# A change to a kernel

A Trainium2 kernel in Tile. Each change is traced through the code before it is run; then its result is given, and at the end why.

## The inputs

From the reference program:

~~~python
D_MODEL = 1024
BATCH = 1
SEQ = 256
DEPTH = 2
CHUNK = 64
N_MEM = 256
D_MIX = D_MODEL
D_GLA = D_MIX // 2
D_SGU = D_MIX - D_GLA
GLA_HEADS = 4
D_QK = D_GLA // 2
GLA_DK = D_QK // GLA_HEADS
GLA_DV = D_GLA // GLA_HEADS
GATE_RANK = 16
GATE_TEMP = 16.0
SGU_GROUPS = 4
SGU_BLOCK = 128
SGU_CH = D_SGU // SGU_GROUPS
XATTN_HEADS = 4
XATTN_DH = D_MODEL // XATTN_HEADS
N_EXPERTS = 16
N_EXPERT_GROUPS = 4
EXPERTS_PER_GROUP = N_EXPERTS // N_EXPERT_GROUPS
TOP_K = 2
D_EXPERT = D_MODEL // 2
DN_ALPHA = (2.0 * DEPTH) ** 0.25
DN_BETA = (8.0 * DEPTH) ** -0.25
LN_EPS = 1e-5
RMS_EPS = 1e-6
D_IN = 2 * D_QK + 2 * D_GLA + GATE_RANK + 2 * D_SGU
DEPTH_2 = 1
F32 = jnp.float32
EPS = 1e-6
PLE_DIM = 256
A_HEADS = 8
A_HEAD_DIM = 64
A_WIDTH = A_HEADS * A_HEAD_DIM
MOBA_BLOCK = 256
MOBA_TOPK = 3
MOBA_QCHUNK = 16
SSD_D_INNER = D_MODEL
SSD_HEAD_DIM = 64
SSD_HEADS = SSD_D_INNER // SSD_HEAD_DIM
SSD_GROUPS = 2
SSD_D_STATE = 128
SSD_CONV = 4
SSD_CHUNK = 256
MOE_GROUPS = 4
OFF_Q = 0
def setup_inputs(seed=0):
    out = dict(first_inputs(seed))
    for name, value in second_inputs(seed + 1).items():
        if name != "x":
            out[name + "_2"] = value
    return out
def setup_inputs(seed=0):
    import zlib
    import numpy as np
    out = dict(_drawn_inputs(seed))
    spreads = {}
    factors = {'d_skip_2': 5.133,
     'ssd_norm_g_2': 3.056,
     'ffn_norm_g_2': 2.682,
     'b_rg_2': 4.382,
     'b_re_2': 8.0,
     'final_norm_g_2': 2.857}
    for name, (base, spread) in spreads.items():
        noise = np.random.default_rng([zlib.crc32(name.encode()), seed]).standard_normal(out[name].shape)
        drawn = base * np.exp(spread * noise) if base else spread * noise
        out[name] = jnp.asarray(drawn.astype(out[name].dtype))
    for name, factor in factors.items():
        out[name] = (out[name] * factor).astype(out[name].dtype)
    return out
~~~

## The kernel

This version passes the check below. Parts that the changes do not touch are left out, as marked.

~~~python
from contextlib import nullcontext
import concourse.bass as bass
import concourse.tile as tile
from concourse import mybir
F32 = mybir.dt.float32
F32R = mybir.dt.float32r
I32 = mybir.dt.int32
BF16 = mybir.dt.bfloat16
AF = mybir.ActivationFunctionType
OP = mybir.AluOpType
AX = mybir.AxisListType
PSUM = bass.MemoryType.PSUM
T = 256
D = 1024
KT = D // 128
NE = 16
CAP = 64
# ... lines 18 to 42 stand in the diff
        self.cap = cap
        self.fallback = fallback
    def t8(self, name, shape=None, dtype=F32):
        return self.sb.tile(shape or [128, 2, 1024], dtype, tag="t8", name=name, bufs=self.NT8)
    def s2(self, name, shape, dtype=F32):
        return self.sb.tile(shape, dtype, tag="s2", name=name, bufs=6)
    def sm(self, name, shape, dtype=F32, bufs=2):
        return self.sb.tile(shape, dtype, tag=name, name=name, bufs=bufs)
    def const(self, name, shape, dtype=F32):
        return self.sb.tile(shape, dtype, tag="c_" + name, name=name, bufs=1)
# ... lines 53 to 69 stand in the diff
        return self.tt(out, a, b, OP.mult)
    def add(self, out, a, b):
        self.tt(out, a, b, OP.add)
    def stt(self, out, a, s, b, op0, op1, **k):
        return self.nc.vector.scalar_tensor_tensor(out, a, s, b, op0=op0, op1=op1, **k)
    def ts(self, out, a, s1, s2, op0, op1=None):
        if op1 is None:
            return self.nc.vector.tensor_scalar(out, a, s1, None, op0=op0)
        return self.nc.vector.tensor_scalar(out, a, s1, s2, op0=op0, op1=op1)
    def act(self, out, a, f, **k):
        self.nc.scalar.activation(out, a, f, **k)
    def cp(self, out, a):
        return self.nc.scalar.activation(out, a, AF.Copy)
    def rsqrt(self, out, v, eps, scale=1.0):
        n = v.shape[-1]
        self.nc.gpsimd.tensor_scalar(out, v, scale, eps, op0=OP.mult, op1=OP.add)
# ... lines 86 to 90 left out
        self.ident = self.const("ident", [128, 128])
# ... lines 92 to 97 left out
    def setup1(self):
# ... lines 99 to 103 left out
        self.iot = self.const("iot", [128, CAP])
        self.slot = self.const("slot", [128, 1])
# ... lines 106 to 118 left out
        self.ts(self.side, self.half, 16.0, None, OP.mult)
        self.dup = self.const("dup", [128, 128])
        self.i2 = self.dup[:, 0:64]
        for s in range(2):
            self.add(self.dup[:, 64 * s:64 * s + 64], self.ident[:, 0:64], self.ident[:, 64:128])
        nc.gpsimd.iota(self.iot, pattern=[[1, CAP]], base=1, channel_multiplier=0,
                       allow_small_or_imprecise_dtypes=True)
        if self.cap < CAP:
            nc.vector.memset(self.iot[:, self.cap:], -1.0)
        scr = self.s2("scr", [128, 128])
        self.stt(scr[:, 0:64], self.i2, 1.0, self.iot, OP.mult, OP.mult, accum_out=self.slot)
        e = self.s2("e4", [128, 4, 4])
# ... lines 131 to 149 stand in the diff
        raw = self.early.pop(key, None)
        if raw is None:
            raw = self.load(W, k0, segs, nk)
# ... lines 153 to 164 stand in the diff
            if i < split:
                self.ready[key] = self.piece(W, k0, segs, nk)
# ... lines 167 to 184 stand in the diff
        return self.tc.issue_after(ins) if ins else nullcontext()
    def proj(self, x, W, segs, tok=(), feat=(), kt=KT):
        xh, xl = x
        A = {(tt, i): self.acc([128, n]) for i, (c, n) in enumerate(tok) for tt in range(2)}
        Fp = [self.acc([128, 2, T], "facc") for _ in range((len(feat) + 1) // 2)]
        nk = min(kt, 4 if sum(s[1] for s in segs) <= 512 else 2)
        for kh in range(kt // nk):
            w = self.piece(W, kh * nk, segs, nk)
            for tt in range(2):
                for j in range(nk):
                    kk = kh * nk + j
                    f, l = kk == 0, kk == kt - 1
                    sh, sl = xh[:, kk, tt * 128:(tt + 1) * 128], xl[:, kk, tt * 128:(tt + 1) * 128]
                    hi, lo = w[j]
                    for i, (c, n) in enumerate(tok):
                        self.mm(A[tt, i], sh, hi[:, c:c + n], f, False)
# ... lines 201 to 203 left out
            for b, c in enumerate(feat):
                for j in range(nk):
                    kk = kh * nk + j
                    hi, lo = w[j]
# ... lines 208 to 212 left out
    def transpose_split(self, src, kt=KT, name="xT"):
# ... lines 214 to 227 left out
    def layer_norm(self, x, l, i, at_once=False):
# ... lines 229 to 236 left out
        def steps(tt, c, A):
# ... lines 238 to 250 left out
            rs = self.sm("rs", [128, 1])
            if at_once:
# ... lines 253 to 255 left out
                self.act(r[1][:, :, tt * 128:(tt + 1) * 128], x[:, tt, :].rearrange("p (a b) -> p a b", a=KT), AF.Square,
                         scale=0.03125, bias=mv[:, 1:2], accum_out=ss)
# ... lines 258 to 269 left out
    def before_moe(self, x, rw, v, mean, keep, got):
        nc = self.nc
        w, G, B, n = rw
        zT = self.t8("zT", [128, KT, T])
        xs = [self.t8(i, None, F32R) for i in ("xsh", "xsl")]
        lg = self.sm("lg", [128, 40], bufs=1)[:, :2 * n].rearrange("p (t n) -> p t n", t=2)
        sums, q, nm, rs = {}, {}, {}, {}
        def normal(tt, first, copied):
            xt = x[:, tt, :]
            if mean:
                h = xt
                with self.after(first):
                    self.stt(h, xt, nm[tt][:, 0:1], v[:, 0, :], OP.add, OP.mult)
                    self.stt(h, xt, rs[tt], v[:, 1, :], OP.mult, OP.add)
            else:
# ... lines 285 to 293 stand in the diff
        def steps(tt, c, A):
            o = x[:, tt, c * 512:(c + 1) * 512]
            if c == 0:
                sums[tt] = self.sm("zs", [128, 2])
                q[tt] = self.acc([n, 128], "q")
            if mean:
                self.stt(o, o, ALPHA, A, OP.mult, OP.add, accum_out=sums[tt][:, c:c + 1])
            else:
                self.stt(o, A, 0.5, o, OP.mult, OP.add)
            turned, copied = self.turn((zT,), x, tt, c)
            for kk in range(4 * c, 4 * c + 4):
                self.mm(q[tt], w[:, kk, :], zT[:, kk, tt * 128:(tt + 1) * 128], kk == 0, kk == KT - 1)
# ... lines 306 to 309 left out
            rs[tt] = self.sm("rs", [128, 1])
            sq = xs[1][:, tt, :]
            m = first = None
            if mean:
                nm[tt] = m = self.sm("nm", [128, 2])
                self.ts(m[:, 0:1], sums[tt][:, 0:1], sums[tt][:, 1:2], -1.0 / D, OP.add, OP.mult)
                first = self.ts(m[:, 1:2], m[:, 0:1], 0.03125, None, OP.mult).ins
            with self.after(copied):
                self.act(sq, xt, AF.Square, scale=0.03125, bias=m[:, 1:2] if mean else 0.0, accum_out=ss)
            self.rsqrt(rs[tt], ss, 1e-5 if mean else 1e-6)
            if tt == 0:
# ... lines 321 to 337 stand in the diff
        r = self.s2("lnr", [48, 128])
        for i, n in enumerate(("ln_g", "ln_b")):
            self.nc.gpsimd.dma_start(r[24 * i:24 * i + 24], self.a[n][l].rearrange("n (k p) -> (n k) p", p=128))
        p = self.rp([128, 48], "lnp")
        self.nc.tensor.transpose(p, r, self.ident[0:48, 0:48])
        c = self.sm("lnc", [128, 2, 3, KT], bufs=1)
        self.cp(c, p.rearrange("p (a n k) -> p a n k", a=2, n=3))
        return c
    def turn(self, r, x, tt, c, gb=None):
        p = self.rp([128, 4, 128], "trp")
        for j in range(4):
            kk = 4 * c + j
            last = self.nc.tensor.transpose(p[:, j, :], x[:, tt, kk * 128:(kk + 1) * 128], self.ident)
        o = [t[:, 4 * c:4 * c + 4, tt * 128:(tt + 1) * 128] for t in r]
        if gb:
            t = self.s2("t32", [128, 4, 128])
# ... lines 354 to 364 left out
    def rms_norm(self, x, g, out, v=None, tts=(0, 1)):
        if v is None:
            v = self.vec([g])
        for tt in tts:
# ... lines 369 to 371 left out
            rs = self.sm("rs", [128, 1])
# ... lines 373 to 375 left out
    def proj_full(self, x, W, done, meanwhile=None):
        A = {(tt, c): self.acc([128, 512]) for tt in range(2) for c in range(2)}
        last, early = [None] * 5, None
        for k0 in (0, 4):
# ... lines 380 to 402 left out
    def mixer1(self, xT, l, mid=None):
        nc, a = self.nc, self.a
        W = a["w_in"][l]
        ws = self.s2("ws", [128, 4, 128])
# ... lines 407 to 421 left out
        for tt in range(2):
# ... lines 423 to 426 left out
        for tt in range(2):
# ... lines 428 to 430 left out
        for tt in range(2):
# ... lines 432 to 440 left out
        for tt in range(2):
# ... lines 442 to 451 left out
        A, _ = self.proj(xT, W, [(512, 512)], tok=[(0, 512)])
        vr = self.t8("vr")
        for tt in range(2):
            self.cp(vr[:, tt, 0:512], A[tt, 0])
        self.flush()
        A, _ = self.proj(xT, W, [(1024, 512)], tok=[(0, 512)])
        for tt in range(2):
# ... lines 459 to 462 left out
        for i, c0 in enumerate((2064, 1552)):
            A, _ = self.proj(xT, W, [(c0, 512)], tok=[(0, 512)])
            for tt in range(2):
                self.act(uv[:, tt, i * 512:(i + 1) * 512], A[tt, 0], AF.Gelu_apprx_tanh)
            if i == 0:
                for tt in range(2):
# ... lines 469 to 473 left out
                    rs = self.sm("rs4", [128, 4])
                    self.rsqrt(rs, mv[:, :, 1], 1e-5)
                    vv = uv[:, tt, 0:512]
                    for g in range(4):
                        o = uv[:, tt, g * 128:(g + 1) * 128]
                        self.ts(o, o, mv[:, g, 0:1], rs[:, g:g + 1], OP.subtract, OP.mult)
                    self.mul(vv, vv, v2[:, 1, :])
                    self.add(vv, vv, v2[:, 2, :])
        S = self.sb.tile([128, 2, 2, 128], F32, tag="m", name="S", bufs=1)
# ... lines 483 to 489 stand in the diff
                    for pr in range(2):
                        self.mm(pk[:, pr], kd[q0:q0 + 64, tt, pr * 128:(pr + 1) * 128],
                                vr[q0:q0 + 64, tt, pr * 256:(pr + 1) * 256], True, True)
                    for pr in range(2):
                        for s in range(2):
                            b = S[64 * s:64 * s + 64, pr, s, :]
                            if c == 0:
                                nc.vector.tensor_copy(b, pk[64 * s:64 * s + 64, pr, s, :])
                            else:
                                self.stt(b, b, eb[64 * s:64 * s + 64, pr, c:c + 1],
                                         pk[64 * s:64 * s + 64, pr, s, :], OP.mult, OP.add)
                    for pr in range(2):
                        self.mm(po[q0:q0 + 64, pr, :], qT[:, pr, c * 64:(c + 1) * 64],
                                S[:, pr].rearrange("p a b -> p (a b)"), True, True)
                ss = self.sm("ss4", [128, 4])
                sq = self.s2("sq", [128, 4, 128])
# ... lines 506 to 508 left out
                rs = self.sm("rs4", [128, 4])
# ... lines 510 to 521 left out
        for tt in range(2):
# ... lines 523 to 529 left out
    def mem_T(self):
        mem = self.t8("mem")
        self.nc.sync.dma_start(mem, self.a["mem"][0].rearrange("(t p) d -> p t d", p=128))
        return self.transpose_split(mem, name="mT")
    def mem_k(self, mT, l):
        kT = self.t8("kT", [128, 8, T])
        def step(c):
            _, Fp = self.proj(mT, self.a["wk_x"][l], [(c * 512, 512)], feat=[0, 128, 256, 384])
            for i in range(2):
                self.cp(kT[:, 4 * c + 2 * i:4 * c + 2 * i + 2, :], Fp[i])
        return kT, step
    def mem_v(self, mT, l):
        v = self.t8("v")
        def step(c):
            A, _ = self.proj(mT, self.a["wv_x"][l], [(c * 512, 512)], tok=[(0, 512)])
            for tt in range(2):
                self.cp(v[:, tt, c * 512:(c + 1) * 512], A[tt, 0])
        return v, step
    def xattn(self, xT, kv, l, after, meanwhile):
# ... lines 549 to 553 left out
        def query(c):
            _, Fp = self.proj(xT, a["wq_x"][l], [(c * 512, 512)], feat=[0, 128, 256, 384])
# ... lines 556 to 558 left out
        def scores(h):
            with self.urgent("xs"):
                ps = self.rp([128, 2, T], "sc")
# ... lines 562 to 577 left out
        def mix(h, e):
            with self.urgent("xm"):
                pt = self.rp([128, 2, T], "pt")
                for tt in range(2):
                    for mt in range(2):
                        nc.tensor.transpose(pt[:, mt, tt * 128:(tt + 1) * 128],
                                            e[:, tt, mt * 128:(mt + 1) * 128], self.ident)
                pT = self.s2("pT", [128, 2, T])
                self.cp(pT, pt)
                po = self.rp([128, 2, T], "pov")
                for j in range(2):
                    for mt in range(2):
                        f0 = (2 * h + j) * 128
                        self.mm(po[:, j, :], v[:, mt, f0:f0 + 128], pT[:, mt, :], mt == 0, mt == 1)
                self.split(oh[:, 2 * h:2 * h + 2, :], ol[:, 2 * h:2 * h + 2, :], po)
        query(0)
        e0, e1 = scores(0), scores(1)
        query(1)
        mix(0, e0)
        e0 = scores(2)
        mix(1, e1)
# ... lines 599 to 605 stand in the diff
    def router_weights(self, parts, name=None):
        nc = self.nc
        n = sum(p[0].shape[-1] for p in parts)
        w = self.const(name, [128, KT, n]) if name else self.s2("rw", [128, KT, n])
        bias = self.sm("rb%d" % n, [128, n], bufs=1)
        o = 0
        for wp, bp in parts:
            k = wp.shape[-1]
# ... lines 614 to 617 left out
    def fold(self, rw, g, b=None):
        nc = self.nc
        w, bias, n = rw
        gw = self.sm("gw", [128, KT, 20], bufs=1)[:, :, :n]
# ... lines 622 to 643 left out
        self.nc.vector.tensor_reduce(r, c, axis=AX.X, op=OP.add)
# ... lines 645 to 648 left out
        self.nc.vector.tensor_reduce(m, v, axis=AX.X, op=OP.max)
# ... lines 650 to 652 left out
    def route1(self, lg):
# ... lines 654 to 661 left out
        gr = self.rank4(gsc, 2, "gr")
# ... lines 663 to 676 left out
    def route2(self, lg):
# ... lines 678 to 680 left out
        self.ts(gs, rk[:, :, 0, :], 0.0, None, OP.is_equal)
        sel = self.sm("sel", [128, 2, 16], BF16)
        for tt in range(2):
            self.stt(sel[:, tt, :].rearrange("p (g e) -> p g e", e=4), rk[:, tt, 1:5, :], 2.0,
                     gs[:, tt, :, None].to_broadcast([128, 4, 4]), OP.is_lt, OP.mult)
        def weights():
# ... lines 687 to 689 left out
            self.nc.vector.tensor_reduce(pw, e[:, :, 0:4], axis=AX.X, op=OP.add)
            gate = self.sm("gate", [128, 2, 16], bufs=1)
            self.mul(gate, sel, e[:, :, 4:20])
            den = self.sm("den", [128, 2])
            self.nc.vector.tensor_reduce(den, gate, axis=AX.X, op=OP.add)
            self.mul(den, den, pw)
            self.nc.vector.reciprocal(den, den)
# ... lines 697 to 704 stand in the diff
        self.mm(pp[:, 0, :], self.upb, sel[:, 0, :], True, True)
        self.mm(pp[:, 1, :], self.oneb, sel[:, 0, :], True, False)
        self.mm(pp[:, 1, :], self.upb, sel[:, 1, :], False, True)
        pos = self.sm("pos", [128, 2, 16], bufs=1)
# ... lines 709 to 736 stand in the diff
        over = None
        if self.fallback:
            pp = self.rp([128, 16], "cnt")
            for tt in range(2):
                self.mm(pp, self.oneb, sel[:, tt, :], tt == 0, tt == 1)
            cm = self.sm("cm", [128, 1])
            nc.vector.tensor_reduce(cm, pp, axis=AX.X, op=OP.max)
            flag = self.sm("flag", [128, 1], I32)
            go = self.sm("go", [128, 2, 16], bufs=1)
# ... lines 746 to 752 stand in the diff
            g2 = gate.rearrange("p t (e i) -> p t e i", i=2)
            self.split(gp[:, :, :, 0, :], gp[:, :, :, 1, :], g2)
            pg = self.rp([128, 8, 2, 2], "pg")
            for e in range(8):
                for tt in range(2):
                    self.mm(pg[:, e], Dm[:, tt, 2 * e:2 * e + 2, :].rearrange("p e s -> p (e s)"),
                            gp[:, tt, e].rearrange("p i j -> p (i j)"), tt == 0, tt == 1)
# ... lines 760 to 847 stand in the diff
    def overflow(self, over, Y, source, Wg, Wu, Wd):
        if over is None:
            return
        nc, tc = self.nc, self.tc
        flag, go = over
        rv = nc.values_load(flag[0:1, 0:1], min_val=0, max_val=1)
        with tc.If(rv > 0):
            xt = source() if callable(source) else source
            xT = self.t8("fxT", [128, KT, T])
            for k2 in range(KT // 2):
                p = self.rp([128, 2, T], "ftp")
                for j in range(2):
                    for tt in range(2):
                        kk = 2 * k2 + j
                        nc.tensor.transpose(p[:, j, tt * 128:(tt + 1) * 128],
                                            xt[:, tt, kk * 128:(kk + 1) * 128], self.ident)
                self.cp(xT[:, 2 * k2:2 * k2 + 2, :], p)
            room, turn = self.t8("fw", [128, 4, 512]), 0
            with tc.For_i(0, NE) as e:
# ... lines 867 to 869 left out
                for i, W in enumerate((Wg, Wu)):
                    A = [self.rp([128, 512], "facc") for _ in range(2)]
# ... lines 872 to 910 left out
        self.hv = self.const("hv", [128, 3, 16])
# ... lines 912 to 924 left out
        po = []
        sm = self.sm("asm", [128, 2, 8], bufs=1)
# ... lines 927 to 989 left out
        Y = []
        def heads(h0, n):
            c = h0 // 8
            if h0 % 8 == 0:
                Y[:] = [self.acc([128, 8, 64], "ssy") for _ in range(2)]
            for h in range(h0, h0 + n):
                with self.urgent("sc"):
                    p = self.rp([128, 256], "csr")
                    for tt in range(2):
                        nc.tensor.transpose(p[:, tt * 128:(tt + 1) * 128],
                                            cs[:, tt, h:h + 1].to_broadcast([128, 128]), self.ident)
                with self.urgent("se"):
                    e = self.s2("se", [128, 384])
                    for o, r, k in ((e[:, 0:256], p, cs[:, 0, h:h + 1]),
                                    (e[:, 256:384], p[:, 128:256], cs[:, 1, h:h + 1])):
                        if h % 2:
                            self.ts(o, r, k, 0.0, OP.subtract, OP.min)
                        else:
                            self.act(o, r, AF.Relu, scale=-1.0, bias=k)
                    self.act(e, e, AF.Exp, scale=1.0 if h % 2 else -1.0)
                    self.stt(e[:, 0:256], e[:, 0:256], dt[:, 0, h:h + 1], cb[c][:, 0:256], OP.mult, OP.mult)
                    self.stt(e[:, 256:384], e[:, 256:384], dt[:, 1, h:h + 1], cb[c][:, 256:384], OP.mult, OP.mult)
                x0, x1 = (xs[:, i, h * 64:(h + 1) * 64] for i in range(2))
                with self.urgent("sy"):
                    self.mm(Y[0][:, h % 8, :], e[:, 0:128], x0, True, True)
                    self.mm(Y[1][:, h % 8, :], e[:, 128:256], x0, True, False)
                    self.mm(Y[1][:, h % 8, :], e[:, 256:384], x1, False, True)
            if (h0 + n) % 8:
                return
            for tt in range(2):
                o = u[:, tt, c * 512:(c + 1) * 512]
                self.mul(o.rearrange("p (h d) -> p h d", h=8),
                         xs[:, tt, c * 512:(c + 1) * 512].rearrange("p (h d) -> p h d", h=8),
                         self.hv[:, 2, 8 * c:8 * c + 8, None].to_broadcast([128, 8, 64]))
                self.add(o, o, Y[tt].rearrange("p h d -> p (h d)"))
                self.mul(o, o, zs[:, tt, c * 512:(c + 1) * 512])
                ss = self.sm("ss", [128, 1])
                sq = self.s2("ssq", [128, 512])
                self.act(sq, o, AF.Square, accum_out=ss)
                rs = self.sm("rs", [128, 1])
                self.rsqrt(rs, ss, 1e-6, 1.0 / 512.0)
                self.stt(o, o, rs, v[:, 0, c * 512:(c + 1) * 512], OP.mult, OP.mult)
        return u, heads
    def mixer2(self, x, hT, after, meanwhile):
        nc, a = self.nc, self.a
        W = a["w_in_2"][0]
        A, _ = self.proj(hT, W, [(1024, 512)], tok=[(0, 512)])
        va = self.t8("va", [128, 3, 512])
        qk = self.t8("qk", [128, 8, T])
        v, rows = va[:, 0:2, :], va[:, 2, 0:T]
        self.flush()
        rx = self.sm("rsx", [128, 4], bufs=1)
        rs, half = ([rx[:, i + tt:i + tt + 1] for tt in range(2)] for i in (0, 2))
        for tt in range(2):
# ... lines 1044 to 1048 left out
        for tt in range(2):
# ... lines 1050 to 1053 left out
        for tt in range(2):
# ... lines 1055 to 1061 left out
        def conv(i):
            _, Fp = self.proj(hT, W, [(2560 + i * 512, 512)], feat=[0, 128, 256, 384])
# ... lines 1064 to 1085 left out
        A, _ = self.proj(hT, W, [(1536, 512), (4096, 16)], tok=[(0, 512), (512, 16)])
        dt = self.sm("dt", [128, 2, 16], bufs=1)
        dn = self.s2("dn", [128, 2, 16])
        for tt in range(2):
            self.stt(dt[:, tt, :], A[tt, 1], rs[tt], self.hv[:, 0, :], OP.mult, OP.add)
            self.act(zs[:, tt, 0:512], A[tt, 0], AF.Silu, scale=rs[tt])
        xs = self.t8("xs")
        for k2 in range(4):
            for tt in range(2):
                p = self.rp([128, 2, 128], "xsp")
                for j in range(2):
                    nc.tensor.transpose(p[:, j, :], xc[:, 2 * k2 + j, tt * 128:(tt + 1) * 128], self.ident)
                nc.vector.tensor_copy(xs[:, tt, k2 * 256:(k2 + 1) * 256], p.rearrange("p a b -> p (a b)"))
        self.stt(dn, dt, -1.0, dt, OP.mult, OP.min)
        self.act(dn, dn, AF.Exp)
        self.act(dn, dn, AF.Ln, bias=1.0)
        self.stt(dt, dt, 0.0, dn, OP.max, OP.add)
        A, _ = self.proj(hT, W, [(2048, 512)], tok=[(0, 512)])
        for tt in range(2):
            self.act(zs[:, tt, 512:1024], A[tt, 0], AF.Silu, scale=rs[tt])
        ga = self.t8("ga")
        gb = self.t8("gb")
        def gates(g, c0, c):
            A, _ = self.proj(hT, W, [(c0 + c * 512, 512)], tok=[(0, 512)])
            for tt in range(2):
# ... lines 1111 to 1121 stand in the diff
                o = ga[:, tt, c * 512:(c + 1) * 512]
                self.stt(o, o, 1.0, A[tt, 0], OP.add, OP.mult)
        uT = self.transpose_split(u, name="uT")
        for c in range(2):
            A, _ = self.proj(uT, a["w_out_b_2"][0], [(c * 512, 512)], tok=[(0, 512)])
            for tt in range(2):
                o = gb[:, tt, c * 512:(c + 1) * 512]
                self.stt(o, o, 1.0, A[tt, 0], OP.add, OP.mult)
                self.add(o, o, ga[:, tt, c * 512:(c + 1) * 512])
        gT = self.transpose_split(gb, name="gT")
        self.proj_full(gT, a["w_out_2"][0], after(), meanwhile)
    def ple_load(self):
        o = self.t8("ple")
# ... lines 1135 to 1137 left out
    def ple_turn(self, o):
        pt = o[:, 0, 0:512].rearrange("p (t d) -> p t d", t=2)
        t = self.t8("pT", [128, 2, 2, T], F32R)
        hi, lo = t[:, 0], t[:, 1]
# ... lines 1142 to 1147 left out
    def ple_proj(self, hi, lo, o):
        for c in range(2):
            w = self.piece(self.a["w_ple_proj_2"][0], 0, [(c * 512, 512)], 2)
            ps = [self.rp([128, 512], "plp") for _ in range(2)]
# ... lines 1152 to 1159 left out
    def tail(self, x, Y, ple):
# ... lines 1161 to 1163 left out
        for tt in range(2):
# ... lines 1165 to 1181 left out
        self.NRAW, self.NHL, self.NT8, self.GR = self.bufs
        with tc.tile_pool(name="sb", bufs=1) as self.sb, \
                tc.tile_pool(name="ps", bufs=1, space=PSUM) as self.ps:
# ... lines 1185 to 1188 left out
    def body(self, upto):
        nc, a = self.nc, self.a
        x = self.const("x", [128, 2, D])
        for tt in range(2):
# ... lines 1193 to 1197 left out
        for l in range(self.layers):
            def mid():
                nonlocal mT
                mT = self.mem_T()
            mT = None
# ... lines 1203 to 1206 left out
            if l == 0:
                k, ks = self.mem_k(mT, l)
                v, vs = self.mem_v(mT, l)
# ... lines 1210 to 1220 left out
            vs(1)
# ... lines 1222 to 1225 left out
            got = []
            def after():
                return self.before_moe(x, rw, v_, True, None, got)
            self.xattn(xT0, (k, v), l, after, lambda: self.preload(l, a["w_gate"][l], a["w_up"][l], a["w_down"][l]))
            if upto == ("x2", l):
                return x
            def fill(where):
                nonlocal k, v, vs
                if where == "next":
# ... lines 1235 to 1264 stand in the diff
            part, xT = self.layer_norm(x, l, 2, l + self.ao > 1)
            for tt in range(2):
                for c in range(2):
                    part(tt, c, Y[tt, c])
            if upto == ("x3", l):
                self.flush()
                return x
        got = []
        def after():
            rw = self.router_weights([(a["w_rg_2"][0], a["b_rg_2"][0]), (a["w_re_2"][0], a["b_re_2"][0])])
            rw = self.fold(rw, self.cw[:, 60:68])
            v = self.vec([a["ffn_norm_g_2"][0]])
            return self.before_moe(x, rw, v, False, self.t8("h2"), got)
        self.mixer2(x, xT, after, lambda: self.preload(2, a["w_gate_2"][0], a["w_up_2"][0], a["w_down_2"][0]))
        if upto == "m2":
            return x
        def hidden():
            return self.rms_norm(x, a["ffn_norm_g_2"][0], self.t8("h2"))
        ple = None
        def fill(where):
# ... lines 1285 to 1295 stand in the diff
_INS = ['x', 'mem', 'w_in', 'w_a2', 'b_a', 'gla_norm_g', 'w_s', 'b_s', 'sgu_ln_g', 'sgu_ln_b', 'w_out',
        'wq_x', 'wk_x', 'wv_x', 'wo_x', 'w_router', 'b_router', 'w_gate', 'w_up', 'w_down', 'ln_g', 'ln_b',
        'p_2', 'mix_norm_g_2', 'w_in_2', 'conv_w_2', 'conv_b_2', 'dt_bias_2', 'a_log_2', 'd_skip_2',
        'ssd_norm_g_2', 'w_out_a_2', 'w_out_b_2', 'w_out_2', 'ffn_norm_g_2', 'w_rg_2', 'b_rg_2', 'w_re_2',
        'b_re_2', 'w_gate_2', 'w_up_2', 'w_down_2', 'w_ple_proj_2', 'w_ple_gate_2', 'final_norm_g_2']
def kernel(**inputs):
# ... lines 1302 to 1307 left out
    arrays, aps = {}, {}
    for name in _INS:
        a = _np.ascontiguousarray(inputs[name])
        arrays[f"in_{name}_dram"] = a
        aps[name] = nc.dram_tensor(f"in_{name}_dram", a.shape, _mybir.dt.from_np(a.dtype),
# ... lines 1313 to 1318 left out
~~~

## The check

Each version is built for the chip and then run in the instruction-level simulator with its race detector on. The run must end, and the outputs must be finite and agree with the reference within bounds. A version can fail by a data race, a semaphore race, a deadlock, NaN or inf, wrong values, a read of memory that it has not written, or a refusal by the build. The simulator fills memory that was never written with NaN and refuses most reads of bytes that still belong to an earlier tile. Tile gives a tile its slot at its first write; tiles of one tag take their slots in the order in which the code first writes them, while other ready work may be reordered; a deadlock over slots is found when the kernel is built. The race detector takes semaphore waits and drains, with what follows from them, as order. Queue order serves between TensorE's matmuls and transposes, except in the row-tile case below; on another engine it does not order a compute instruction's write after an earlier compute instruction's read, whatever the distance. It also counts as data races, when nothing orders them, two engines on one PSUM bank and 32-partition quadrant, reads included; two matmuls from different row tiles of one tiling mode into one bank and quadrant; and two Pool instructions in which different Q7 cores both read or both write the same 16 partitions, the cores being counted from each operand's start partition. A wait on an engine's compute instruction covers its earlier compute instructions. Most reads of SBUF or PSUM bytes last written under another tensor's name are refused, padding included.

## Change 1, to the kernel above

~~~diff
--- before.py
+++ after.py
@@ -18,25 +18,17 @@
 ALPHA = 4.0 ** 0.25
 NEG = -1.0e30
 class Net:
-    def __init__(self, tc, aps, cap=CAP, fallback=True, layers=2, bufs=(7, 6, 9, 2), HEAD=2, flex=((7, 0), (7, 4), (7, 4)), native=(), first=(2, 2, 2), whole=((0,) * 6,) * 3, late=2, n1=0, gus=2, xgd=(), hp=("ln", "xm"), ao=1, so=1, plat=12, an=((2, 4), (3, 5), 3)):
+    def __init__(self, tc, aps, cap=CAP, fallback=True, layers=2, bufs=(7, 6, 9, 2), flex=(0, 4, 2), late=2,
+                 hp=("ln", "xm"), ao=1, plat=6, an=((2, 4), (3, 5), 3)):
         self.hp = hp
         self.ao = ao
         self.plat = plat
         self.an = an
-        self.ssdorder = ([0, 4, -1, 8, 12, -1, -1, -1], [0, -1, 4, -1, 8, -1, 12, -1], [-1, 0, -1, 4, -1, 8, -1, 12], [0, -1, 4, 8, -1, 12, -1, -1], [0, 4, -1, 8, -1, 12, -1, -1])[so]
-        self.xgd = xgd
-        self.gus = gus
-        self.n1 = n1
         self.late = late
-        self.whole = whole
-        self.first = first
-        self.native = native
         self.flex = flex
         self.early = {}
         self.ready = {}
         self.due = []
-        self.hold = None, None
-        self.HEAD = HEAD
         self.bufs = bufs
         self.layers = layers
         self.tc, self.nc, self.a = tc, tc.nc, aps
@@ -53,17 +45,9 @@
     def acc(self, shape, name="acc"):
         return self.ps.tile(shape, F32, tag="y", name=name, bufs=4)
     def rp(self, shape, name="rp"):
-        return self.ps.tile(shape, F32, tag="r", name=name, bufs=3)
-    def gp(self, shape, name="gp"):
-        return self.ps.tile(shape, F32, tag="g", name=name, bufs=1)
+        return self.ps.tile(shape, F32, tag="r", name=name, bufs=4)
     def mm(self, out, l, r, start, stop):
         return self.nc.tensor.matmul(out, lhsT=l, rhs=r, start=start, stop=stop, skip_group_check=True)
-    def mm2(self, out, l, w, start, stop):
-        if w[1] is None:
-            self.mm(out, l.bitcast(F32), w[0], start, stop)
-        else:
-            self.mm(out, l, w[0], start, False)
-            self.mm(out, l, w[1], False, stop)
     def tt(self, out, a, b, op):
         return self.nc.vector.tensor_tensor(out, a, b, op=op)
     def mul(self, out, a, b):
@@ -131,19 +115,16 @@
         nc.gpsimd.iota(e, pattern=[[-1, 4], [1, 4]], base=0, channel_multiplier=0,
                        allow_small_or_imprecise_dtypes=True)
         self.ts(self.tri4, e, 0.0, None, OP.is_lt)
-    def load(self, W, k0, segs, nk=4, flex=False):
+    def load(self, W, k0, segs, nk=4):
         n = sum(s[1] for s in segs)
-        if flex:
-            raw = self.t8("raw", [128, nk, n])
-        else:
-            raw = self.sb.tile([128, nk, n], F32, tag="raw", name="raw", bufs=self.NRAW)
+        raw = self.sb.tile([128, nk, n], F32, tag="raw", name="raw", bufs=self.NRAW)
         o = 0
         for c0, w in segs:
             self.tc.keep_in_program_order(self.nc.sync.dma_start(
                 raw[:, :, o:o + w], W[k0 * 128:(k0 + nk) * 128, c0:c0 + w].rearrange("(k p) f -> p k f", p=128)))
             o += w
         return raw
-    def piece(self, W, k0, segs, nk=4, whole=0):
+    def piece(self, W, k0, segs, nk=4):
         key = W.tensor.name, W.offset, k0, segs[0][0]
         if key in self.ready:
             return self.ready.pop(key)
@@ -153,12 +134,11 @@
         n = raw.shape[-1]
         gr = self.GR if n <= 512 else 1
         out = []
-        for j in range(0, nk - whole, gr):
-            hi = self.sb.tile([128, gr, n], F32R, tag="hi", name="whi", bufs=self.NHL)
-            lo = self.sb.tile([128, gr, n], F32R, tag="lo", name="wlo", bufs=self.NHL)
-            self.split(hi, lo, raw[:, j:j + gr])
-            out += [(hi[:, i], lo[:, i]) for i in range(gr)]
-        return out + [(raw[:, j], None) for j in range(nk - whole, nk)]
+        for j in range(0, nk, gr):
+            hl = self.sb.tile([128, 2, gr, n], F32R, tag="hl", name="whl", bufs=self.NHL)
+            self.split(hl[:, 0], hl[:, 1], raw[:, j:j + gr])
+            out += [(hl[:, 0, i], hl[:, 1, i]) for i in range(gr)]
+        return out
     def ahead(self, split, items):
         for i, (W, k0, segs, nk) in enumerate(items):
             key = W.tensor.name, W.offset, k0, segs[0][0]
@@ -167,18 +147,32 @@
             else:
                 self.early[key] = self.load(W, k0, segs, nk)
     def preload(self, i, Wg, Wu, Wd):
-        r, n = self.flex[i]
-        todo = [(W[e], k0, 0) for e in range(2) for W in (Wg, Wu) for k0 in (0, 4)]
-        todo += [(Wd[0], 0, 0), (Wd[0], 0, 512)]
-        for m, (W, k0, c0) in enumerate(todo[:r + n]):
-            self.early[W.tensor.name, W.offset, k0, c0] = self.load(W, k0, [(c0, 512)], flex=m >= r)
-        for W, k0, c0 in todo[:self.first[i]]:
-            self.ready[W.tensor.name, W.offset, k0, c0] = self.piece(W, k0, [(c0, 512)])
+        n = self.flex[i]
+        self.rooms = ["raw"] * self.NRAW + ["t8"] * n + ["hl"] * self.NHL
+        self.loaded = 0
+        todo = [(w, e, h) for p in range(2) for w in (0, 1) for h in range(2) for e in (2 * p, 2 * p + 1)]
+        self.experts = {}
+        for key in todo[:self.NRAW + n]:
+            self.experts[key] = self.expert_load((Wg, Wu, Wd), *key)
+    def expert_load(self, W, w, e, h):
+        if self.loaded < len(self.rooms):
+            room = self.rooms[self.loaded]
+        else:
+            m = (self.loaded - len(self.rooms)) % (self.NRAW + self.NHL)
+            room = "raw" if m < self.NRAW else "hl"
+        self.loaded += 1
+        k, f = (8, 512) if w < 2 else (4, 1024)
+        n = {"raw": self.NRAW, "hl": self.NHL, "t8": self.NT8}[room]
+        raw = self.sb.tile([128, k // 2, f], F32, tag=room, name="we", bufs=n)
+        self.tc.keep_in_program_order(self.nc.sync.dma_start(
+            raw, W[w][e].rearrange("(p k) f -> p k f", k=k)[:, h * (k // 2):(h + 1) * (k // 2), :]))
+        return raw
+    def expert(self, W, w, e, h):
+        key = w, e, h
+        return self.experts.pop(key) if key in self.experts else self.expert_load(W, w, e, h)
     def split(self, hi, lo, src):
-        with self.after(self.hold[0]):
-            self.cp(hi, src)
-        with self.after(self.hold[1]):
-            return self.tt(lo, src, hi.bitcast(F32), OP.subtract)
+        self.cp(hi, src)
+        return self.tt(lo, src, hi.bitcast(F32), OP.subtract)
     def urgent(self, what):
         return self.tc.high_priority() if what in self.hp else nullcontext()
     def after(self, ins):
@@ -285,9 +279,11 @@
                 h = keep[:, tt, :]
                 with self.after(first):
                     self.stt(h, xt, rs[tt], v[:, 0, :], OP.mult, OP.mult)
+            hv = h.rearrange("p (j k) -> p k j", k=KT)
+            o = [i[:, tt, :].rearrange("p (k j) -> p k j", k=KT) for i in xs]
             with self.after(copied):
-                self.cp(xs[0][:, tt, :], h)
-            self.tt(xs[1][:, tt, :], h, xs[0][:, tt, :].bitcast(F32), OP.subtract)
+                self.cp(o[0], hv)
+            self.tt(o[1], hv, o[0].bitcast(F32), OP.subtract)
         def part(tt, c, A):
             with self.urgent("bm"):
                 return steps(tt, c, A)
@@ -321,17 +317,16 @@
                 return turned
             for t in range(2):
                 qs = self.s2("qs", [n, 128])
-                last = self.cp(qs, q[t]).ins
+                self.cp(qs, q[t])
                 p = self.rp([128, n], "lgp")
                 nc.tensor.transpose(p, qs, self.ident[0:n, 0:n])
                 if mean:
                     g = self.sm("lgt", [128, n])
                     self.stt(g, G, nm[t][:, 0:1], p, OP.mult, OP.add)
                     p = g
-                last2 = self.stt(lg[:, t, :], p, rs[t], B, OP.mult, OP.add)
+                self.stt(lg[:, t, :], p, rs[t], B, OP.mult, OP.add)
             normal(0, first, copied)
-            normal(1, last2.ins if self.n1 else first, None)
-            got.append(last)
+            normal(1, first, None)
         got.extend((lg, xs))
         return part
     def norm_cols(self, l):
@@ -483,7 +478,7 @@
         nc.vector.memset(S, 0.0)
         with self.urgent("gla"):
             for tt in range(2):
-                po = self.gp([128, 2, 256], "po")
+                po = self.rp([128, 2, 256], "po")
                 for ch in range(2):
                     c, q0 = 2 * tt + ch, 64 * ch
                     pk = self.rp([128, 2, 2, 128], "pk")
@@ -599,7 +594,7 @@
         e1 = scores(3)
         mix(2, e0)
         mix(3, e1)
-        if l == 0 and self.HEAD:
+        if l == 0:
             self.mT1 = self.mem_T()
         self.flush()
         self.proj_full((oh, ol), a["wo_x"][l], after(), meanwhile)
@@ -697,8 +692,9 @@
             self.mul(gate, gate, den[:, :, None].to_broadcast([128, 2, 16]))
             return gate
         return sel, weights
-    def moe(self, lg, xs, held, route, Wg, Wu, Wd, fill, source):
+    def moe(self, lg, xs, route, Wg, Wu, Wd, fill, source):
         nc = self.nc
+        W = Wg, Wu, Wd
         with self.urgent("rt"):
             sel, weights = route(lg)
         pp = self.rp([128, 2, 16], "pp")
@@ -709,28 +705,28 @@
         self.stt(pos, pp, 1.0, sel, OP.add, OP.mult)
         Dm = self.t8("Dm", [128, 2, 16, 64], F32R)
         def slots(e, n):
-            return self.tt(Dm[:, :, e:e + n, :], self.iot[:, None, None, :].to_broadcast([128, 2, n, 64]),
+            self.tt(Dm[:, :, e:e + n, :], self.iot[:, None, None, :].to_broadcast([128, 2, n, 64]),
                     pos[:, :, e:e + n, None].to_broadcast([128, 2, n, 64]), OP.is_equal)
-        XG, DT, H = {}, {}, {}
-        def gather(e, ks, bank):
+        XG = {}
+        def gather(e, ks):
             if e >= NE:
                 return
             if e not in XG:
-                XG[e] = [self.t8("XG", [128, 4, 4, 128], F32R) for _ in range(2)]
+                XG[e] = self.t8("XG", [128, KT, 4, 64])
             with self.urgent("ga"):
-                for kk in ks:
-                    p = bank([128, 2, 4, 64], "gath")
-                    for tt in range(2):
+                for k in ks:
+                    p = self.rp([128, 2, 4, 64], "gath")
+                    for kk in (k, k + 1):
                         for i in range(2):
-                            self.mm(p[:, i], xs[i][:, tt, kk * 128:(kk + 1) * 128], Dm[:, tt, e:e + 4, :],
-                                    tt == 0 and i == 0, tt == 1)
-                    o = XG[e][kk // 4][:, :, kk % 4, :].rearrange("p e (i s) -> p i e s", i=2)
-                    if bank == self.rp and kk in self.xgd:
-                        nc.vector.tensor_copy(o, p)
+                            for tt in range(2):
+                                self.mm(p[:, kk - k], xs[i][:, tt, kk * 128:(kk + 1) * 128], Dm[:, tt, e:e + 4, :],
+                                        tt == 0 and i == 0, tt == 1 and i == 1)
+                    if k % 4:
+                        nc.vector.tensor_copy(XG[e][:, k:k + 2], p)
                     else:
-                        self.cp(o, p)
-        first = slots(0, 4).ins
-        gather(0, range(KT), self.rp)
+                        self.cp(XG[e][:, k:k + 2], p)
+        slots(0, 4)
+        gather(0, (0, 2, 4, 6))
         slots(4, 4)
         slots(8, 8)
         gate = weights()
@@ -746,7 +742,7 @@
             self.stt(go, pos, float(self.cap), gate, OP.is_gt, OP.mult)
             over = (flag, go)
         fill("head")
-        gsl = self.sm("gsl", [128, 16])
+        gsl = self.sm("gsl", [128, 8])
         Y = {(tt, c): self.acc([128, 512], "ysum") for tt in range(2) for c in range(2)}
         def slot_gates():
             gp = self.sm("gparts", [128, 2, 8, 2, 2], F32R, bufs=1)
@@ -760,88 +756,84 @@
             gd = self.sm("gd", [128, 8, 2])
             nc.vector.tensor_reduce(gd, pg.rearrange("p e i j -> p e j i"), axis=AX.X, op=OP.add)
             self.mul(gd, gd, self.side[:, None, :].to_broadcast([128, 8, 2]))
-            pg = self.rp([128, 16], "pg")
-            self.mm(pg, self.dup, gd.rearrange("p a b -> p (a b)"), True, True)
-            nc.vector.tensor_copy(gsl, pg)
-        turns = {}
-        def whole(e):
-            i = turns[e] = turns.get(e, -1) + 1
-            return self.whole[0 if e == 0 else 1 if e == 1 else 2][i]
-        S = {}
-        def up(e, i):
+            nc.vector.tensor_reduce(gsl, gd, axis=AX.X, op=OP.add)
+        def up(i, w):
             p = self.rp([128, 512], "gu")
-            for kh in range(2):
-                for j, w in enumerate(self.piece((Wg, Wu)[i][e], kh * 4, [(0, 512)], whole=whole(e))):
-                    kk = kh * 4 + j
-                    self.mm2(p, XG[e // 4 * 4][kk // 4][:, e % 4, kk % 4, :], w, kk == 0, kk == KT - 1)
-            S[e, i] = self.s2("gus", [128, 512])
-            return self.cp(S[e, i], p).ins
-        def middle(e):
-            with self.urgent("mid"):
-                pt = self.rp([128, 2, 4, 64], "gut")
-                for i in range(2):
-                    s = S.pop((e, i))
-                    for f in range(4):
-                        self.mm(pt[:, i, f, :], s[:, f * 128:(f + 1) * 128], self.i2, True, True)
-                sg = self.s2("sg", [128, 4, 64])
-                self.act(sg, pt[:, 0], AF.Silu)
-                m = self.mul(sg, sg, pt[:, 1]).ins
-                H[e] = self.s2("hh", [128, 4, 128], F32R)
-                self.split(H[e][:, :, 0:64], H[e][:, :, 64:128], sg)
-            return m
-        def rows(e):
+            g = XG[i // 2 * 4]
+            for h in range(2):
+                ws = [self.expert(W, w, 2 * i + s, h) for s in range(2)]
+                for j in range(4):
+                    kk = 4 * h + j
+                    for s in range(2):
+                        self.mm(p[64 * s:64 * s + 64], g[:, kk, 2 * (i % 2) + s, :], ws[s][:, j, :],
+                                kk == 0, kk == KT - 1)
+            return p
+        H, DT = {}, {}
+        def middle(pg, pu):
+            t = self.t8("mid", [128, 3, 512])
+            sg, h = t[:, 0], t[:, 1].rearrange("p (j q) -> p j q", j=4)
+            self.act(sg, pg, AF.Silu)
+            self.mul(h.rearrange("p j q -> p q j"), sg.rearrange("p (q j) -> p q j", j=4),
+                     pu.rearrange("p (q j) -> p q j", j=4))
+            return h, t[:, 2].rearrange("p (j q) -> p j q", j=4)
+        def turned(i, h):
+            pt = self.rp([128, 4, 128], "gut")
+            for j in range(4):
+                nc.tensor.transpose(pt[:, j, :], h[0][:, j, :], self.ident)
+            H[i] = h[1]
+            self.cp(H[i], pt)
+        def rows(i):
             with self.urgent("rows"):
                 p = self.rp([128, 2, T], "dtp")
-                for i in range(2):
+                for s in range(2):
                     for tt in range(2):
-                        nc.tensor.transpose(p[:, i, tt * 128:(tt + 1) * 128],
-                                            pos[:, tt, e + i:e + i + 1].to_broadcast([128, 128]), self.ident)
-                t = self.s2("DT", [128, 2, T], F32R)
-                self.ts(t, p, self.slot, None, OP.is_equal)
-                DT[e], DT[e + 1] = t[:, 0], t[:, 1]
-        def down(e):
-            h = H.pop(e)
-            for c in range(2):
-                p = self.rp([128, 512], "dn")
-                for f, w in enumerate(self.piece(Wd[e], 0, [(c * 512, 512)], whole=whole(e))):
-                    self.mm2(p, h[:, f, :], w, f == 0, f == 3)
-                if c in self.native:
-                    dn = self.s2("dh", [128, 512])
-                    self.act(dn, p, AF.Copy, scale=gsl[:, e:e + 1])
-                    for tt in range(2):
-                        self.mm(Y[tt, c], DT[e][:, tt * 128:(tt + 1) * 128].bitcast(F32), dn, e == 0, e == NE - 1)
-                    continue
-                with self.urgent("dn"):
+                        nc.tensor.transpose(p[:, s, tt * 128:(tt + 1) * 128],
+                                            pos[:, tt, 2 * i + s:2 * i + s + 1].to_broadcast([128, 128]), self.ident)
+                DT[i] = self.s2("DT", [128, T], F32R)
+                for s in range(2):
+                    h = slice(64 * s, 64 * s + 64)
+                    self.ts(DT[i][h], p[h, s], self.slot[h], None, OP.is_equal)
+        def down(i):
+            h = H.pop(i)
+            ps = [self.rp([128, 512], "dn") for _ in range(2)]
+            for jh in range(2):
+                ws = [self.expert(W, 2, 2 * i + s, jh) for s in range(2)]
+                for j in range(2):
+                    f = 2 * jh + j
+                    for c in range(2):
+                        for s in range(2):
+                            self.mm(ps[c][64 * s:64 * s + 64], h[:, f, 64 * s:64 * s + 64],
+                                    ws[s][:, j, c * 512:(c + 1) * 512], f == 0, f == 3)
+            return ps
+        def spread(i, ps):
+            with self.urgent("dn"):
+                for c, p in enumerate(ps):
                     dh = self.s2("dh", [128, 512], F32R)
                     dl = self.s2("dl", [128, 512], F32R)
-                    self.act(dh, p, AF.Copy, scale=gsl[:, e:e + 1])
-                    self.stt(dl, p, gsl[:, e:e + 1], dh.bitcast(F32), OP.mult, OP.subtract)
+                    self.act(dh, p, AF.Copy, scale=gsl[:, i:i + 1])
+                    self.stt(dl, p, gsl[:, i:i + 1], dh.bitcast(F32), OP.mult, OP.subtract)
                     for tt in range(2):
-                        d = DT[e][:, tt * 128:(tt + 1) * 128]
-                        self.mm(Y[tt, c], d, dh, e == 0, False)
-                        self.mm(Y[tt, c], d, dl, False, e == NE - 1)
-        m = [held, held]
-        for e in range(NE):
-            self.hold = (m[1], first) if e == 0 else (m[1] if self.gus & 1 else None, None)
-            m[0] = up(e, 0)
-            self.hold = (None, first) if e == 0 else (None, None)
-            m[1] = up(e, 1)
-            self.hold = None, None
-            middle(e)
-            if e == NE - 2 and over:
+                        d = DT[i][:, tt * 128:(tt + 1) * 128]
+                        self.mm(Y[tt, c], d, dh, i == 0, False)
+                        self.mm(Y[tt, c], d, dl, False, i == NE // 2 - 1)
+        for i in range(NE // 2):
+            pg = up(i, 0)
+            gather(i // 2 * 4 + 4, (4 * (i % 2),))
+            pu = up(i, 1)
+            h = middle(pg, pu)
+            gather(i // 2 * 4 + 4, (4 * (i % 2) + 2,))
+            if i == 0:
+                slot_gates()
+            if i == NE // 2 - 1 and over:
                 self.tc.keep_in_program_order(
                     nc.vector.tensor_scalar(flag, cm, float(self.cap), None, op0=OP.is_gt))
-            gather(e // 4 * 4 + 4, range(2 * (e % 4), 2 * (e % 4) + 2), self.gp)
-            if e == 1:
-                slot_gates()
-            fill(e)
-            if e % 2:
-                rows(e - 1)
-            if e:
-                self.hold = (m[0] if self.gus & 2 else None), None
-                down(e - 1)
-        self.hold = None, None
-        down(NE - 1)
+            rows(i)
+            fill(i)
+            ps = down(i - 1) if i else None
+            turned(i, h)
+            if i:
+                spread(i - 1, ps)
+        spread(i, down(i))
         fill("next")
         self.overflow(over, Y, source, Wg, Wu, Wd)
         return Y
@@ -1111,11 +1103,11 @@
                 self.act(g[:, tt, c * 512:(c + 1) * 512], A[tt, 0], AF.Tanh, scale=half[tt])
         u, heads = self.ssd(xs, bc, zs, dt)
         todo = [(ga, 4112, 0), (ga, 4112, 1), (gb, 5136, 0), (gb, 5136, 1)]
-        for w in self.ssdorder:
+        for w in [0, -1, 4, -1, 8, -1, 12, -1]:
             if w < 0:
                 gates(*todo.pop(0))
             else:
-                heads(*w)if isinstance(w,tuple) else heads(w, 4)
+                heads(w, 4)
         for c in range(2):
             A, _ = self.proj(oT, a["w_out_a_2"][0], [(c * 512, 512)], tok=[(0, 512)], kt=4)
             for tt in range(2):
@@ -1235,30 +1227,18 @@
                     if l + 1 < self.layers:
                         W, V = a["w_in"][l + 1], a["wv_x"][1]
                         items = [(V, 0, [(0, 512)], 4), (V, 4, [(0, 512)], 4)]
-                        if self.HEAD == 1:
-                            items = [(a["wk_x"][1], k0, [(512, 512)], 4) for k0 in (0, 4)] + items
                         self.ahead(self.an[0][0], (items + [(W, k0, [(0, 512), (1536, 16)], 2) for k0 in (0, 2, 4, 6)])[:self.an[0][1]])
                     else:
                         W = a["w_in_2"][0]
                         self.ahead(self.an[1][0], [(W, k0, [(c0, 512)], 4) for c0 in (1024, 0, 512) for k0 in (0, 4)][:self.an[1][1]])
                 if l:
                     return
-                if where == "head" and self.HEAD:
-                    mT = self.mT1
-                    k, ks = self.mem_k(mT, 1)
+                if where == "head":
+                    k, ks = self.mem_k(self.mT1, 1)
                     ks(0)
-                    if self.HEAD > 1:
-                        ks(1)
-                    self.ks = ks
-                if where == "tail" and self.HEAD < 3:
-                    mT = self.mem_T()
-                    if self.HEAD == 0:
-                        k, ks = self.mem_k(mT, 1)
-                        ks(0)
-                        ks(1)
-                    if self.HEAD == 1:
-                        self.ks(1)
-                    v, vs = self.mem_v(mT, 1)
+                    ks(1)
+                if where == "tail":
+                    v, vs = self.mem_v(self.mem_T(), 1)
                     vs(0)
             Y = self.moe(*got, self.route1, a["w_gate"][l], a["w_up"][l], a["w_down"][l], fill, x)
             fill("tail")
@@ -1285,11 +1265,11 @@
             nonlocal ple
             if where == "head":
                 ple = self.ple_load()
-            if where == 1:
+            if where == 0:
                 ple = self.ple_turn(ple) + (ple,)
             if where == self.plat:
                 self.ple_proj(*ple)
-            elif where == "next":
+            if where == "next":
                 self.ahead(self.an[2], [(a["w_ple_gate_2"][0], k0, [(c0, 512)], 4) for k0 in (0, 4) for c0 in (0, 512)])
         Y = self.moe(*got, self.route2, a["w_gate_2"][0], a["w_up_2"][0], a["w_down_2"][0], fill, hidden)
         return self.tail(x, Y, ple[2])
~~~

### Trace

1. The hunks, in order.
- `__init__`: options removed; `flex=(0, 4, 2)`, `plat=6`.
- `rp`: tag "r" goes from 3 to 4 banks; tag "g" and `mm2` are removed.
- `load`/`piece`: tags "hi" and "lo" merge into "hl", `[128, 2, gr, n]`, 6 slots.
- `preload`/`expert_load`: fp32 expert weights land in "raw", "t8" or "hl", rows read as `(p k)`; `split` loses its holds.
- `normal`: `xs` is written with permuted features.
- `before_moe`: `got` holds only `lg, xs`.
- `po` moves to "r"; the `HEAD` test is dropped.
- `moe`: `held` is removed; `gather` sums hi and lo; `gsl` is `[128, 8]`; experts run in pairs on partitions 0:64 and 64:128.
- The SSD order, the `fill` branches and the ple trigger points become fixed.

2. Space. PSUM: "y" 4 + "r" 4 = 8 banks; `gath` is 2·4·64·4 = 2048 bytes, one bank. SBUF: "hl" is 2·2·512·4 = 8192 bytes × 6, equal to the old 2 × 6 × 4096. Expert tiles `[128,4,512]` and `[128,2,1024]` are 8192 bytes, `XG` 8192, `mid` 6144. No SBUF tag grows.

3. Arguments. `moe(*got, route, Wg, Wu, Wd, fill, source)` gets two items from `got.extend((lg, xs))`, matching the new signature. The removed `self.after(...)` holds were issue hints; the data edges of `split` remain.

4. Does the feature permutation match? `o[p,k,j] = h[p, j*8+k]`, so block `kk` of `xs` puts feature `8j+kk` on partition j of `XG`. The weight view `"(p k) f -> p k f", k=8` puts row `8p+k` on partition p, and `ws[s][:, j]` in half h is k = 4h+j = kk. They agree. In `middle`, `h[p,j,q] = sg[p,4q+j]*pu[p,4q+j]`; the transpose puts feature `4q+j` on partition q. `Wd` with k=4 has row `4p+k`, and f = 2jh+j selects it. Both contractions pair like with like.

5. Do start flags clear a live group? The Trainium skill, "PSUM — Partial Sum Buffer", states that a first matmul clears the written-bits of the whole bank on the quadrants it writes, and that groups in different quadrants are independent. In `gather`, all four matmuls of `kk = k` precede the start of `k + 1`; the data stays and nothing adds to it afterwards. In `up`, s=0 writes quadrants 0 and 1, s=1 writes 2 and 3, each starting at `kk == 0`. `down` does the same on two banks with `f == 0`. All operands span 128 partitions, so these are column tiles, not row tiles.

6. Gather coverage. `gather(0, (0, 2, 4, 6))` fills `XG[0]`. Trip 0 writes k=0 and 2 of `XG[4]`, trip 1 writes k=4 and 6, and trip 2 is the first reader, `XG[2 // 2 * 4]`. Trips 6 and 7 ask for e=16 and return. Expert `2i+s` sits at index `2*(i%2)+s`: trip 3, s=1 gives expert 7 = 4+3.

7. Gates and scatter. `gd[p,e,j]` is masked by `side`; the sum over j leaves, on partition p, the gate of expert `2e + p//64` at slot `p%64`, if `side` is the half mask that the old `dup` sum also needs. The lines that fill `half` are left out; the factor 16.0 passes once through either form. `DT[i][h]` compares `pos` of expert `2i+s` with `slot[h]`, which is `p%64 + 1`; both halves are written before `spread`. `gsl` is written at `i == 0`, first read in `spread(0)` on trip 1. `Y` starts at `i == 0` and `spread(i, down(i))` closes pair 7. Empty slots hold zeros, so `Silu` gives 0.

8. Two engines on one bank? `pg` is read by ScalarE alone and `pu` by VectorE alone. In `spread` both read `p`, but `dl` takes `dh.bitcast(F32)`, so it waits for the activation. Each `gath` tile has a single reader. The VectorE operations take one PSUM tensor each, and `DT[i][h]`, `p[h, s]`, `slot[h]` share a start partition.

9. Slots of "r". A trip writes `gu`, `gath`, `gu`, then `middle` frees both `gu`; `gath`, `dtp` and the `plp` of trip 6 have readers traced directly after them; `dn` ×2 plus `gut` hold three. The peak stays under 4. In the GLA loop `po` holds one and `pk` rotates in the other three.

10. Slots of "raw" in layer 0. `preload` fills all 7 with `todo[0:7]` and no longer splits two of them. `fill("head")` then traces four "raw" loads of `wk_x` before `up(0, 0)`. Is this a cycle? The first load needs a slot that `up(0, 0)` frees. That group needs `XG[0]`, `todo[0:4]` and the tile `gu`; the earlier "r" tiles `pp`, `gath`, `cnt` do not depend on `mem_k`, whose `proj` uses `self.acc`, tag "y". So `up(0, 0)` is ready work that may move ahead, and it frees four slots. `kT` precedes `XG[4]` in "t8" and needs only those loads. Key `(1,1,1)` goes to "hl" after the eight `whl` tiles, which drain through the `facc` matmuls. The chain has no loop. Where `proj_full` calls `meanwhile` relative to its own loads is left out.

11. Later expert loads rotate over 7 "raw" and 6 "hl" slots; each pair `ws` is read by the matmuls right after it. With n=4 the preloaded keys 8 to 10 are `(0,2,0)`, `(0,3,0)`, `(0,2,1)`, popped in `up(1, 0)`. Every preloaded key is consumed.

12. Slots of "t8", 9 in all, by the printed tiles. Layer 1: `xs` 2, weights 4, `Dm`, `XG[0]`, `XG[4]` = 9; `mid` needs one more, and `up(0, 1)`, which it depends on, frees key 7. Layer 0: `xs` 2, `mT1` 2, `Dm`, `XG[0]`, `kT`, `XG[4]`, `mid` = 9, and `mT1` goes after `ks(1)`. Last block, trip 2: `xs` 2, `Dm`, `ple`, `pT`, `XG[4]`, `XG[8]`, two `mid` = 9, since `h2` is released after `normal` and the earlier `mid` after `down(0)`. The counts are tight but fit. "s2" holds two `DT` and up to four `dh`/`dl`, which is 6.

13. Names and first writes. `we` is written whole by its DMA before any read, whichever tag it uses. `mid[:, 0]`, `[:, 1]`, `[:, 2]` are written by the activation, the multiply and `self.cp(H[i], pt)` ahead of their readers. `ple_turn` at trip 0 precedes `ple_proj` at trip 6.

14. Weighing. Layouts, flags, bank sharing and first writes all close on printed lines. The riskiest new access is the `wk_x` load in `fill("head")` with all seven "raw" slots held; it is closed by `Fp = [self.acc(...)]` in `proj`, which leaves `up(0, 0)` free to run first. A slot deadlock from an unprinted "t8" tile ranks as the main remaining possibility. The version is expected to pass.

Verdict before the run: it passes the check (chance of passing: 77 in 100).

### Result

The version passed the check. It also gave the right result on a Trainium2 chip.

## Why change 1 passed

A near version deadlocked:

~~~text
DeadlockException: Deadlock detected!
Tile we_9133 (needed by I-9134, InstDMACopy from kernel.py::167) is waiting for a slot of tag 'hl' of pool 'sb' (bufs=6); all of that tag's slots are held by we_8982, we_9003, we_9005, we_9015, we_9017, we_9050.
Tile mid_8914 (needed by I-8915, InstActivation from kernel.py::64) is waiting for a slot of tag 't8' of pool 'sb' (bufs=9); all of that tag's slots are held by Dm_8794, XG_8796, XG_8886, ple_8862, we_8647, we_8649, we_8651, xsh_8544, xsl_8545.
If the tiles on a line above must be live at the same time, raise bufs= for their tag or give some of them another tag.
[cut]
~~~

From that version to this one:

~~~diff
--- before.py
+++ after.py
@@ -19,5 +19,5 @@
 NEG = -1.0e30
 class Net:
-    def __init__(self, tc, aps, cap=CAP, fallback=True, layers=2, bufs=(7, 6, 9, 2), flex=(0, 4, 4), late=2,
+    def __init__(self, tc, aps, cap=CAP, fallback=True, layers=2, bufs=(7, 6, 9, 2), flex=(0, 4, 2), late=2,
                  hp=("ln", "xm"), ao=1, plat=6, an=((2, 4), (3, 5), 3)):
         self.hp = hp
~~~

The deciding place is tag "t8", 9 slots, on trip 0 of the last `moe`. `flex=(0, 4, 2)` keeps it within bounds.

`preload` puts `todo[7:7+n]` into "t8". `up(0, 1)` frees key 7; keys 8 to 10 are first read in `up(1, 0)`. With n=4 the holders are the nine in the message: `xsh`, `xsl`, `Dm`, `ple`, two `XG`, and three `we`, likely keys 8 to 10. `mid_8914` gets no slot.

The deciding rule comes from the check's description, not from a skill page: tiles of one tag are first written in code order. In tag "r", the `gut` of `turned(0, h)` reads `mid` and precedes the `gu` of `up(1, 0)`, so those weights cannot be freed. `XG[0]` is last read later, in `up(1, 1)`. The wait of `we_9133` on "hl" likely follows: weights loaded ahead for matmuls stuck behind `gut`.

With n=2 only key 8 stays: 2+1+1+2+1 = 7, `mid` makes 8, `pT` makes 9. On trip 1 `up(1, 0)` frees key 8 for the second `mid`. Layer 1 keeps n=4 safely because it has no `ple`: 2+1+2+3 = 8, and `mid` is the ninth. No run with n=3 is shown.

The trace in hindsight. A side remark is false: step 1 says that the ple trigger points become fixed, but `where == self.plat` still reads an option, and nothing rests on it. Step 12 decided the case, but only in part: it applied the right test to layer 1, then counted the last block at trip 2, after the preloaded "t8" weights are gone. Trips 0 and 1, each at 9 of 9, went uncounted. Step 14 ranked the `wk_x` load as riskiest and feared an unprinted tile; the near deadlock came from printed ones. Step 7 rested on left-out lines for `side`, step 10 on the left-out call of `meanwhile`, step 12 on two tiles for `mT1`. The pass settles these and the slot doubt, and the chip run confirms the values.

To carry over. When prefetched weights borrow slots of a shared tag, count that tag's holders on the first trips of every call of the loop, with the extra tiles each caller adds. A slot counts as freed only if its reader does not stand, in the write order of another tag, behind a tile that needs the waiting one.
